# A change to a kernel

A Trainium2 kernel in raw Bass for eight cores. Each change is traced through the code before it is run; then its result is given, and at the end why.

## The inputs

From the reference program:

~~~python
D_MODEL = 1024
BATCH = 1
SEQ = 512
DEPTH = 2
N_Q_HEADS = 16
N_KV_HEADS = 2
HEAD_DIM = 64
Q_PER_KV = N_Q_HEADS // N_KV_HEADS
WINDOW = 128
ATTN_BLOCK = 128
ROPE_THETA = 500000.0
ROT_DIM = HEAD_DIM // 4
SGU_WIDTH = 1024
SGU_GROUPS = 8
SGU_GROUP_DIM = SGU_WIDTH // SGU_GROUPS
SGU_CHUNK = 128
FFN_DIM = 2816
CONV_WIDTH = 3
NORM_EPS = 1e-6
Q_END = N_Q_HEADS * HEAD_DIM
K_END = Q_END + N_KV_HEADS * HEAD_DIM
V_END = K_END + N_KV_HEADS * HEAD_DIM
Z_END = V_END + 2 * SGU_WIDTH
IN_COLS = Z_END + 2 * D_MODEL
kernel_name = "hybrid_gmlp_swa_sink_convffn_adaln"
_drawn_inputs = setup_inputs
def setup_inputs(seed: int = 0) -> dict:
    key = jax.random.key(seed)
    ks = jax.random.split(key, 24)
    L, D = DEPTH, D_MODEL
    nrm = lambda k, shape, s: jax.random.normal(k, shape, jnp.float32) * s
    offsets = jax.random.randint(ks[2], (BATCH, 1), 0, 2048, dtype=jnp.int32)
    return {
        "x": nrm(ks[0], (BATCH, SEQ, D), 1.0),
        "c": nrm(ks[1], (BATCH, D), 1.0),
        "positions": offsets + jnp.arange(SEQ, dtype=jnp.int32)[None, :],
        "ada_w": nrm(ks[3], (L, D, 6 * D), D ** -0.5),
        "ada_b": nrm(ks[4], (L, 6 * D), 0.02),
        "norm1_w": 1.0 + nrm(ks[5], (L, D), 0.05),
        "w_in": nrm(ks[6], (L, D, IN_COLS), D ** -0.5),
        "attn_sinks": nrm(ks[7], (L, N_Q_HEADS), 0.5),
        "sgu_ln_w": 1.0 + nrm(ks[8], (L, SGU_WIDTH), 0.05),
        "sgu_ln_b": nrm(ks[9], (L, SGU_WIDTH), 0.02),
        "sgu_w": nrm(ks[10], (L, SGU_GROUPS, SGU_CHUNK, SGU_CHUNK), SGU_CHUNK ** -0.5),
        "sgu_b": 1.0 + nrm(ks[11], (L, SGU_GROUPS, SGU_CHUNK), 0.05),
        "proj_a": nrm(ks[12], (L, SGU_WIDTH, D), SGU_WIDTH ** -0.5),
        "proj_b": nrm(ks[13], (L, N_Q_HEADS * HEAD_DIM, D), (N_Q_HEADS * HEAD_DIM) ** -0.5),
        "w_out": nrm(ks[14], (L, D, D), D ** -0.5),
        "norm2_w": 1.0 + nrm(ks[15], (L, D), 0.05),
        "ffn_w_gate": nrm(ks[16], (L, D, FFN_DIM), D ** -0.5),
        "ffn_w_up": nrm(ks[17], (L, D, FFN_DIM), D ** -0.5),
        "ffn_conv_w": nrm(ks[18], (L, CONV_WIDTH, FFN_DIM), CONV_WIDTH ** -0.5),
        "ffn_conv_b": nrm(ks[19], (L, FFN_DIM), 0.01),
        "ffn_w_down": nrm(ks[20], (L, FFN_DIM, D), FFN_DIM ** -0.5),
        "final_norm_w": 1.0 + nrm(ks[21], (D,), 0.05),
    }
def setup_inputs(seed=0):
    import zlib
    import numpy as np
    out = dict(_drawn_inputs(seed))
    spreads = {}
    factors = {'attn_sinks': 8.0, 'sgu_ln_w': 3.954, 'sgu_ln_b': 8.0, 'sgu_b': 2.833, 'ffn_conv_b': 8.0}
    for name, (base, spread) in spreads.items():
        noise = np.random.default_rng([zlib.crc32(name.encode()), seed]).standard_normal(out[name].shape)
        drawn = base * np.exp(spread * noise) if base else spread * noise
        out[name] = __import__('jax').numpy.asarray(drawn.astype(out[name].dtype))
    for name, factor in factors.items():
        out[name] = (out[name] * factor).astype(out[name].dtype)
    return out
~~~

## The kernel

This version passes the check below. Parts that the changes do not touch are left out, as marked.

~~~python
import math
from contextlib import ExitStack
import numpy as np
import concourse.bass as bass
from concourse import mybir
from concourse.alu_op_type import AluOpType as ALU
F32 = mybir.dt.float32
F32R = mybir.dt.float32r
I32 = mybir.dt.int32
ACT = mybir.ActivationFunctionType
P = 128
D = 1024
S = 512
DEPTH = 2
HEADS = 16
KV_HEADS = 2
HD = 64
ROT = HD // 4
WINDOW = 128
THETA = 500000.0
SGU = 1024
GROUPS = 8
CHUNK = 128
FFN = 2816
CONV = 3
EPS = 1e-6
DT = D // P
FT = FFN // P
Q_END = HEADS * HD
K_END = Q_END + KV_HEADS * HD
V_END = K_END + KV_HEADS * HD
U_END = V_END + SGU
Z_END = U_END + SGU
BC = 2 * P
CORES = 8
OWN = S // CORES
HALO = CONV - 1
COLS_X = OWN + DEPTH * (HALO + WINDOW)
# ... lines 39 to 41 left out
NI = [COLS_X - i for i in IN0]
NM = [COLS_X - m for m in MAIN0]
NO = [COLS_X - o for o in OUT0]
def rows_of(n):
    return [min(P, n - b) for b in range(0, n, P)]
KEY_ROWS = [rows_of(n) for n in NI]
Q_ROWS = [rows_of(n) for n in NM]
NM0, KB0 = NM[0], len(KEY_ROWS[0])
MIXES = sum(2 * len(q) for q in Q_ROWS)
MASKS = sum(len(q) for q in Q_ROWS)
C_IDENT = 0
C_VALID = C_IDENT + P
C_MASK = C_VALID + COLS_X
C_MIX = C_MASK + MASKS * 2 * P
C_END = C_MIX + MIXES * P
V_FREQ, V_SIGN, V_ROT, V_ADAB = range(4)
V_N1, V_N2, V_CW = (V_ADAB + n * DT for n in (6, 7, 8))
V_CB = V_CW + CONV * FT
V_LAYER = V_CB + FT - V_ADAB
V_FN = V_ADAB + DEPTH * V_LAYER
V_END_COLS = V_FN + DT
MAGIC = 1.5 * 2.0 ** 23
TWO_PI = 2.0 * math.pi
# ... lines 65 to 67 left out
PI_IN = float(np.nextafter(np.float32(math.pi), np.float32(0)))
NEG = -1.0e30
SEGS = [(k, min(k + DT, FT)) for k in range(0, FT, DT)]
ADA_GROUPS = 6 * DEPTH
ADA_FIRST = 2
ADA_TILES = (ADA_GROUPS - ADA_FIRST) * DT
SH1, SC1, G1, SH2, SC2, G2 = range(6)
RING, SPLIT, ADA_RING = 5, 4, 6
HI_AHEAD, LO_AHEAD = 3, 2
IDLE_SUM, IDLE_NORM = 6, 14
UNITS = [DT * len(q) for q in Q_ROWS]
HALVED = (("ZV", "G", "UP", "D"), ())
ADA_DOTS = {"U": (0, 1, 1, 1), "ZV": (2,) * 4, "GA": (3, 4, 3, 4), "GB": (4, 3, 4, 3), "PA": (2, 3, 2, 3),
            "PB": (2,) * 4, "G": (0, 0) + (0, 1) * 4 + (0,), "UP": (0,) + (1,) * 10, "D": (3, 3, 3, 0)}
class User:
    def __init__(self, kind, l, i, blocks):
        self.kind, self.l, self.i, self.blocks = kind, l, i, blocks
        self.steps = []
def schedule():
    users, blocks, tiles = [], [], []
    waiting = list(range(ADA_FIRST, ADA_GROUPS))
    def add(kind, l, i, parts=0, kts=(DT,)):
        mine = []
        for n in range(parts):
            mine.append(len(blocks))
            blocks.append((l, kind, i * parts + n if parts > 1 else i, kts[n % len(kts)]))
            dots = ADA_DOTS.get(kind, (0,) * 11)[i] if l == 0 else 0
            if kind == "D":
                dots = dots * (n + 1) // parts - dots * n // parts
            for _ in range(dots):
                tiles.append(len(blocks) - 1 + LO_AHEAD)
        users.append(User(kind, l, i, mine))
        if parts:
            add_sums(l)
    def add_sums(l):
        while waiting and len(tiles) >= DT * (waiting[0] - ADA_FIRST + 1) \
                and len(blocks) > tiles[DT * (waiting[0] - ADA_FIRST + 1) - 1]:
            users.append(User("ADA", l, waiting.pop(0), []))
    def add_norm(l, i):
        add("RMS", l, i)
        if i:
            add_sums(l)
        add("NORM", l, i)
    for l in range(DEPTH):
        add_norm(l, 2 * l)
        add("KV", l, 0, 1)
        for kind in ("U", "ZV", "Q"):
            for i in range(4):
                add(kind, l, i, 1)
        for i in range(4):
            add("MIX", l, i)
            add("GA", l, i, 1)
        for kind in ("GB", "PA", "PB", "O"):
            for i in range(4):
                add(kind, l, i, 1)
# ... lines 123 to 140 left out
        after = next(p for p, u in enumerate(users) if u.l == l and u.kind == "PB")
        spans.append(range(mine[0] - 1, max(mine[-1] + 1, after)))
    for p, u in enumerate(users):
        slots = range(2) if any(p in span for span in spans) else range(4)
        u.p, u.slot = p, None
        if u.kind not in ("NORM", "ADA"):
            u.slot = min(slots, key=lambda n: last_use[n])
            u.nth, u.prev = used[u.slot], last_use[u.slot]
            u.upper = used[2:]
            used[u.slot] += 1
            last_use[u.slot] = p
        u.t = counts.setdefault(("T", u.l), 0)
        u.aux = counts.setdefault("aux", 0)
        if u.kind in ("RMS", "MIX"):
            counts["aux"] += 1
        elif joined(u) or turned(u):
            counts[("T", u.l)] += 1
    return users, blocks, tiles
def halved(l, kind):
    return kind in HALVED[l]
def joined(u):
    return halved(u.l, u.kind) and u.kind in ("G", "UP")
def turned(u):
    return u.l == DEPTH - 1 and u.kind in ("UP", "D")
def upright(u):
    return u.kind == "ZV" and not halved(u.l, "ZV")
def put_off(u):
    return joined(u) and u.kind == "UP" and u.i < FT // 2 - 1
def parts_ahead(u, ahead):
    return [b + ahead for b in u.blocks] if u is not None else []
class Chain:
    def __init__(self, eng, sem):
        self.eng, self.sem, self.n = eng, sem, 0
    def count(self, ins):
        ins.then_inc(self.sem, 1)
        self.n += 1
    def link(self, ins):
        self.count(ins)
        self.eng.wait_ge(self.sem, self.n)
def trunk_kernel(nc, x, positions, consts, cols, cond, weights, ada0, ada, sinks, ln, mixw, mixb, out):
# ... lines 181 to 184 left out
    first_b = {(l, kind, i): b for b, (l, kind, i, _) in reversed(list(enumerate(blocks)))}
    pieces = [b for b, (l, kind, _, _) in enumerate(blocks) if halved(l, kind)]
    offsets = np.cumsum([0] + [P * kt * BC for _, _, _, kt in blocks]).tolist()
    def place(name, shape, dtype, offset):
        return nc.alloc_sbuf_tensor_at(name, shape, dtype, offset=offset)
    o = [192]
    def at(name, shape, dtype):
        t = place(name, shape, dtype, o[0])
        o[0] += -(-4 * int(np.prod(shape[1:])) // 32) * 32
        return t
    X = at("X", [P, DT, COLS_X], F32)
    shared = o[0]
    block_bytes = 4 * DT * BC
    h_at = o[0]
    o[0] += 4 * DT * 2 * NI[0]
    H = [place(f"H{l}", [P, DT, 2, NI[l]], F32R, h_at) for l in range(DEPTH)]
    mixers = o[0]
    HF, YS, YA, GA, GB, LN, MIXB, FF, VT, M = ([] for _ in range(10))
    for l in range(DEPTH):
        o[0] = mixers
        HF.append(at(f"HF{l}", [P, DT, NI[l]], F32))
        after_h = o[0]
        YS.append(at(f"YS{l}", [P, DT, NM[l]], F32))
        one = 4 * DT * NM[l]
        YA.append(place(f"YA{l}", [P, DT, NM[l]], F32, h_at))
        GA.append(place(f"GA{l}", [P, DT, NM[l]], F32, h_at + 2 * one))
        if l == 0:
            MIXB.append(place(f"MIXB{l}", [P, GROUPS, NM[l]], F32, h_at + one))
            LN.append(place(f"LN{l}", [P, 2, SGU], F32, h_at + 2 * one))
            assert 2 * one + 4 * 2 * SGU <= 4 * DT * 2 * NI[l]
        if halved(l, "D"):
            FF.append(place(f"FF{l}", [P, FT, 2, NO[l]], F32R, mixers))
        else:
            FF.append(place(f"FF{l}", [P, FT, NO[l]], F32, after_h))
        values = o[0]
        M.append(at(f"M{l}", [P, DT, NM[l]], F32))
        GB.append(at(f"GB{l}", [P, DT, NM[l]], F32))
        VT.append(place(f"VT{l}", [P, len(KEY_ROWS[l]), SGU], F32, values))
        o[0] = max(o[0], values + 4 * len(KEY_ROWS[l]) * SGU,
                   mixers + 4 * FT * 2 * NO[l] if halved(l, "D") else after_h + 4 * FT * NO[l])
        if l == 0:
            mixers_end = o[0]
    mixers_free, o[0] = o[0], mixers_end
    ln_at = o[0]
    LN.append(at("LN1", [P, 2, SGU], F32))
    MIXB.append(at("MIXB1", [P, GROUPS, NM[1]], F32))
    MIXW = at("MIXW", [P, GROUPS, CHUNK], F32)
    MWM = at("MWM", [P, 4, 2, CHUNK], F32)
    in_h = 4 * DT * 2 * NI[0] // (4 * D)
    ADA0 = [place(f"ADA0{j}", [P, D], F32, h_at + 4 * D * j if j < in_h else mixers + 4 * DT * NI[0] + 4 * D * (j - in_h))
            for j in range(ADA_FIRST * DT)]
    assert mixers + 4 * DT * NI[0] + 4 * D * (ADA_FIRST * DT - in_h) <= o[0] + 4 * DT * NM0
    CV = place("CV", [P, 2, 2, NO[0]], F32, o[0])
    QF = at("QF", [P, DT, NM0], F32)
    assert len(tiles) == ADA_TILES
    ada_at = o[0]
    ADA = at("ADA", [P, ADA_RING, D], F32)
    wh_at = o[0]
    WH = at("WH", [P, SPLIT, DT, BC], F32R)
    w_at, slot_from, ada_slots = [], [], []
    for n in range(RING):
        w_at.append(o[0])
        slot_from.append(None)
        o[0] += block_bytes
    last_down = first_b[(1, "KV", 0)] - 1
    for offset, end, after in ((h_at + 4 * DT * 2 * NI[1], h_at + 4 * DT * 2 * NI[0], first_b[(0, "UP", FT // 2 - 1)]),
                               (mixers_free, ln_at, last_down),
                               (wh_at, wh_at + SPLIT * block_bytes, pieces[-1]),
                               (ada_at, ada_at + 4 * ADA_RING * D, tiles[-1] - LO_AHEAD)):
        offset = -(-offset // 32) * 32
        while offset + block_bytes <= end:
            if offset >= ada_at and offset < ada_at + 4 * ADA_RING * D:
                ada_slots.append(len(w_at))
# ... lines 258 to 260 left out
    WS = [place(f"WS{n}", [P, DT, BC], F32, offset) for n, offset in enumerate(w_at)]
    WL = [place(f"WL{n}", [P, DT, BC], F32R, offset) for n, offset in enumerate(w_at)]
    w_slot, w_after, w_count = [], [], []
    for b in range(len(blocks)):
        slot = min((n for n, a in enumerate(slot_from) if a is None or a < b), key=lambda n: -1 if slot_from[n] is None else slot_from[n])
# ... lines 266 to 272 left out
        while w_after[b + 1] is None or w_after[b + 1] <= used - LO_AHEAD - 2:
            b += 1
        tile_load.append(b)
    COND = at("COND", [P, D], F32)
    ADA_SUM = at("ADA_SUM", [P, ADA_GROUPS * DT], F32)
    KP = at("KP", [P, KV_HEADS, NI[0]], F32)
    VF = at("VF", [P, KB0, P], F32)
    over = o[0]
    SM = at("SM", [P, 2, 2, 2 * P + 1], F32)
    PT = at("PT", [P, 2, 2, P], F32)
    VRAW = place("VRAW", [P, COLS_X], F32, over)
    FIN = place("FIN", [P, DT, OWN], F32, over)
    CROW = place("CROW", [P, D], F32, over)
    NAT = at("NAT", [P, P], F32)
    LOSB = at("LOSB", [P, 2, NM0], F32)
    POS, POSF = place("POS", [P, COLS_X], I32, o[0] - 4 * 2 * NM0), place("POSF", [P, COLS_X], F32, o[0])
    ACC = place("ACC", [P, COLS_X], F32, o[0])
    TMP = at("TMP", [P, 2, NM0], F32)
    T3 = place("T3", [P, COLS_X], F32, o[0])
    SQ = at("SQ", [P, 2, COLS_X], F32)
    RMS = at("RMS", [P, COLS_X], F32)
    COS = at("COS", [P, COLS_X], F32)
    SIN = at("SIN", [P, COLS_X], F32)
    CST = at("CST", [P, C_END], F32)
    COL = at("COL", [P, V_END_COLS], F32)
    ONES = at("ONES", [P, P], F32)
    MOD = at("MOD", [P, DEPTH, 6 * DT], F32)
    SINK = at("SINK", [P, DEPTH, DT, KV_HEADS], F32)
    WSC = at("WSC", [P, DT], F32)
    EPSC = at("EPSC", [P, 1], F32)
    ROOT = at("ROOT", [P, 1], F32)
    MX = at("MX", [P, 2, 2], F32)
    NMX = at("NMX", [P, 2, 2], F32)
    DEN = at("DEN", [P, 2, 2], F32)
    RDEN = at("RDEN", [P, 2, 2], F32)
    BN = at("BN", [P, KB0, 24], F32)
    MV = at("MV", [P, KB0, 2], F32)
    SD = at("SD", [P, KB0], F32)
    RSV = at("RSV", [P, KB0], F32)
    assert o[0] <= nc.sbuf_usable_end, (o[0], nc.sbuf_usable_end)
    IDENT = CST[:, C_IDENT:C_IDENT + P]
    def column(l, c):
        return COL[:, l * V_LAYER + c:l * V_LAYER + c + 1]
    def mod_cols(l, group):
        return MOD[:, l, group * DT:(group + 1) * DT]
    def attn_mask(l, qb):
        c = C_MASK + (l * len(Q_ROWS[0]) + qb) * 2 * P
        return CST[:, c:c + 2 * P]
    def mix_mask(l, qb, kb):
        c = C_MIX + (l * 2 * len(Q_ROWS[0]) + 2 * qb + kb) * P
        return CST[:, c:c + P]
    def unit(l, w):
        t, qb = divmod(w, len(Q_ROWS[l]))
        return t, qb, Q_ROWS[l][qb], KEY_ROWS[l][qb:qb + 2]
    UNIT0 = [sum(UNITS[:l]) for l in range(DEPTH)]
    with ExitStack() as ctx:
        def sem(name):
            return ctx.enter_context(nc.semaphore(name))
        PS = ctx.enter_context(nc.psum_tensor("PS", [P, 8, 512], F32))
        S_BANK, T_BANK, O_BANK = 4, 6, 7
        w_loaded = [sem(f"w_loaded{n}") for n in range(len(WS))]
        w_hi, w_lo, w_done = sem("w_hi"), sem("w_lo"), sem("w_done")
        bank_free = [sem(f"bank_free{n}") for n in range(4)]
        aux_done = sem("aux_done")
# ... lines 337 to 339 left out
        cond_in, cond_ready, ada0_sum, mod_ready = sem("cond_in"), sem("cond_ready"), sem("ada0_sum"), sem("mod_ready")
        ada_loaded = [sem(f"ada_loaded{n}") for n in range(ADA_RING)]
        ada_sum = sem("ada_sum")
        sq_ready, sq_added = sem("sq_ready"), sem("sq_added")
        xn_ready, wsc_ready = sem("xn_ready"), sem("wsc_ready")
        nt_scaled, h_pre, h_hi, h_plain, h_ready = sem("nt_scaled"), sem("h_pre"), sem("h_hi"), sem("h_plain"), sem("h_ready")
        k_rope, v_raw, v_trans = sem("k_rope"), sem("v_raw"), sem("v_trans")
        ln_var, ln_root, vn_ready = (sem(n) for n in ("ln_var", "ln_root", "vn_ready"))
        ln_in, mix_in, mw_ready = sem("ln_in"), sem("mix_in"), sem("mw_ready")
        y_ready = sem("y_ready")
        q_ready, s_ready, nm_ready, p_ready = sem("q_ready"), sem("s_ready"), sem("nm_ready"), sem("p_ready")
        pn_ready, pt_ready, pt_copied = sem("pn_ready"), sem("pt_ready"), sem("pt_copied")
        o_ready, ya_ready = sem("o_ready"), sem("ya_ready")
        m_ready = sem("m_ready")
        cv_pre, cv_silu, f_hi, f_ready = sem("cv_pre"), sem("cv_silu"), sem("f_hi"), sem("f_ready")
        cols_in, rest_in, const_in, masks_in, pos_in, x_in, sinks_in = (
            sem(n) for n in ("cols_in", "rest_in", "const_in", "masks_in", "pos_in", "x_in", "sinks_in"))
# ... lines 357 to 360 left out
        block = ctx.enter_context(nc.Block())
        def free(u):
            return bank_free[u.slot]
        def wait_freed(eng, u):
            eng.wait_ge(bank_free[u.slot], u.nth + 1)
        def wait_mod(eng, n):
            eng.wait_ge(mod_ready, groups.index(n) + 1)
        def user(kind, l, i):
            return by_name[kind, l, i]
        def result(u):
            if turned(u):
                return PS[:, 2 * u.slot + 1, 0:P].rearrange("p (a n) -> p a n", a=2)
            return PS[:, 2 * u.slot:2 * u.slot + 2, 0:NM[u.l]]
        def wait_result(eng, u):
            if joined(u):
                eng.wait_ge(t_sum, u.t + 1)
            elif turned(u):
                eng.wait_ge(t_turned, u.t + 1)
            else:
                eng.wait_ge(w_done, u.blocks[-1] + 1)
        def wait_loaded(eng, b):
            eng.wait_ge(w_loaded[w_slot[b]], 16 * w_count[b])
        def wait_lo(eng, b):
            eng.wait_ge(w_lo, pieces.index(b) + 1)
        def piece(b):
            return pieces.index(b) % SPLIT
        def wait_f(eng, l, i):
            if halved(l, "D"):
                eng.wait_ge(f_ready, FT // 2 * l + i + 1)
            else:
                wait_freed(eng, user("UP", l, i))
        def norm_start(nn):
            return OUT0[-1] if nn == 2 * DEPTH else IN0[nn // 2] if nn % 2 == 0 else MAIN0[nn // 2]
        def norm_aux(nn):
            return aux_of[("RMS", min(nn // 2, DEPTH - 1), nn)]
        @block.sync
        def _(sp):
            def load_weights(b):
                sp.dma_start(WS[w_slot[b]][:, 0:blocks[b][3]], weights[offsets[b]:offsets[b + 1]]
                             .rearrange("(p k n) -> p k n", p=P, k=blocks[b][3])).then_inc(w_loaded[w_slot[b]], 16)
            sp.dma_start(CROW[0:1, :], cond).then_inc(cond_in, 16)
            for k in range(DT):
                for j in (SC1 * DT + k, SH1 * DT + k):
                    sp.dma_start(ADA0[j][:], ada0[j]).then_inc(ada0_in[j], 16)
                if k == 1:
                    sp.dma_start(X[:], x).then_inc(x_in, 16)
                if k == DT // 2:
                    load_weights(0)
                    sp.dma_start(CST[:, 0:C_VALID], consts[:, 0:C_VALID]).then_inc(const_in, 16)
            for b, (l, kind, i, kt) in enumerate(blocks):
                if b == 0:
                    continue
                if (l, kind, i) == (0, "GA", 0):
                    sp.wait_ge(w_done, first_b[0, "ZV", 3] + 1)
                    sp.dma_start(LN[0][:], ln[0:1].to_broadcast([P, 2, SGU])).then_inc(ln_in, 16)
                    sp.dma_start(MIXB[0][:], mixb[0:1, :, 0:NM[0]].to_broadcast([P, GROUPS, NM[0]])).then_inc(mix_in, 16)
                    sp.dma_start(MIXW[:], mixw[0]).then_inc(mix_in, 16)
                if (l, kind, i, b) == (0, "D", 0, first_b[0, "D", 0]):
                    sp.wait_ge(w_done, first_b[0, "O", 3] + 1)
                    sp.wait_ge(mw_ready, 4)
                    sp.dma_start(LN[1][:], ln[1:2].to_broadcast([P, 2, SGU])).then_inc(ln_in, 16)
                    sp.dma_start(MIXB[1][:], mixb[1:2, :, 0:NM[1]].to_broadcast([P, GROUPS, NM[1]])).then_inc(mix_in, 16)
                    sp.dma_start(MIXW[:], mixw[1]).then_inc(mix_in, 16)
                for t in range(ADA_TILES):
                    if tile_load[t] == b:
                        if t >= ADA_RING:
                            sp.wait_ge(ada_sum, t - ADA_RING + 1)
                        sp.dma_start(ADA[:, t % ADA_RING], ada[t]).then_inc(ada_loaded[t % ADA_RING], 16)
                if w_after[b] is not None:
                    sp.wait_ge(w_done, w_after[b] + 1)
                if w_slot[b] in ada_slots and w_count[b] == 1:
                    sp.wait_ge(ada_sum, ADA_TILES)
                load_weights(b)
                if b == first_b[0, "U", 3]:
                    sp.dma_start(COL[:, V_N2:], cols[:, V_N2:]).then_inc(rest_in, 16)
                    sp.dma_start(CST[:, C_VALID:], consts[:, C_VALID:]).then_inc(masks_in, 16)
                    sp.dma_start(SINK[:].rearrange("p l t h -> p (l t h)"), sinks.to_broadcast([P, DEPTH * HEADS])).then_inc(sinks_in, 16)
            sp.wait_ge(fin_ready, DT)
            sp.dma_start(out, FIN[:]).then_inc(out_stored, 16)
            sp.wait_ge(out_stored, 16)
        @block.tensor
        def _(pe):
            mm = nc.tensor.matmul
            def take(u):
                if u.nth:
                    pe.wait_ge(bank_free[u.slot], u.nth)
            def second(u):
                if u is None:
                    return
                if u.kind == "KV":
                    pe.wait_ge(const_in, 16)
                    pe.wait_ge(v_raw, u.l + 1)
                    for kb, rows in enumerate(KEY_ROWS[u.l]):
                        ins = nc.tensor.transpose(PS[0:rows, 2 * u.slot + 1, kb * P:(kb + 1) * P],
                                                  VRAW[:, kb * P:kb * P + rows], IDENT)
                    ins.then_inc(v_trans, 1)
                elif upright(u):
                    pe.wait_ge(z_curved, u.i + 1)
                    for a in range(2):
                        for kb, rows in enumerate(KEY_ROWS[u.l]):
                            ins = nc.tensor.transpose(PS[0:rows, 2 * u.slot + a, BC + kb * P:BC + (kb + 1) * P],
                                                      CV[:, u.i % 2, a, kb * P:kb * P + rows], IDENT)
                    ins.then_inc(z_turned, 1)
                elif turned(u):
                    pe.wait_ge(n_copied, u.t + 1)
                    nc.tensor.transpose(PS[:, 2 * u.slot + 1, 0:P], NAT[:], IDENT).then_inc(t_turned, 1)
# ... lines 467 to 480 left out
            def transposes(l, w):
                t, qb, q, rows = unit(l, w)
                n = UNIT0[l] + w
                pe.wait_ge(pn_ready, n + 1)
                if n:
                    pe.wait_ge(pt_copied, n)
                for kb in range(2):
                    for h in range(KV_HEADS):
                        c = (2 * kb + h) * P
                        ins = nc.tensor.transpose(PS[0:rows[kb], T_BANK, c:c + q],
                                                  SM[0:q, n % 2, h, kb * P:kb * P + rows[kb]], IDENT[0:q, 0:q])
                ins.then_inc(pt_ready, 1)
# ... lines 493 to 506 left out
            def middle(u, before):
                second(before)
                for w in u.steps:
                    if 0 <= w - 2 < UNITS[u.l]:
                        transposes(u.l, w - 2)
                    if 0 <= w - 3 < UNITS[u.l]:
                        outputs(u.l, w - 3)
# ... lines 514 to 569 left out
            def idle_work(u, count):
                for _ in range(count):
                    mm(PS[:, 2 * u.slot + 1, 0:P], ONES[:], ONES[:], start=True, stop=True)
            def never(k):
                pass
# ... lines 575 to 582 left out
            for u in users:
# ... lines 584 to 593 left out
                if u.kind == "RMS":
# ... lines 595 to 604 left out
                    mm(PS[:, 2 * s, 0:n], ONES[:], SQ[:, 0, 0:n], start=False, stop=False)
                    mm(PS[:, 2 * s, 0:n], ONES[:], SQ[:, 1, 0:n], start=False, stop=True).then_inc(aux_done, 1)
                    if 0 < i < 2 * DEPTH:
                        idle_work(u, IDLE_NORM)
                elif u.kind == "KV":
                    plain(u, HF[l], 0, NI[l], lambda k: pe.wait_ge(h_plain, DT * l + k + 1), before)
                elif upright(u):
                    plain(u, HF[l], 0, NI[l], never, before)
                elif u.kind == "ZV":
# ... lines 614 to 618 left out
                    for kb, rows in enumerate(KEY_ROWS[l]):
# ... lines 620 to 623 left out
                            mm(dst, xh, WH[:, w, k, :], start=k == 0, stop=False)
                            mm(dst, xh, WL[w_slot[b]][:, k, :], start=False, stop=False)
                            ins = mm(dst, xl, WH[:, w, k, :], start=False, stop=k == DT - 1)
                        if kb == len(KEY_ROWS[l]) - 2:
                            middle(u, before)
                    ins.then_inc(w_done, 1)
                elif u.kind == "MIX":
                    pe.wait_ge(vn_ready, sum(len(r) for r in KEY_ROWS[:l + 1]))
                    pe.wait_ge(mw_ready, 4 * l + i + 1)
                    for g in range(2):
                        for qb, q in enumerate(Q_ROWS[l]):
                            for kb in range(2):
                                r = slice(0, KEY_ROWS[l][qb + kb])
                                ins = mm(PS[:, 2 * s + g, qb * P:qb * P + q], VT[l][r, qb + kb, (2 * i + g) * P:(2 * i + g + 1) * P],
                                         MWM[r, 2 * qb + kb, g, 0:q], start=kb == 0, stop=kb == 1)
                    ins.then_inc(aux_done, 1)
                    middle(u, before)
                elif u.kind in ("U", "Q", "GA", "GB"):
                    plain(u, HF[l], MAIN0[l] - IN0[l], NM[l], never, before)
                elif u.kind == "PA":
                    plain(u, YS[l], 0, NM[l], lambda k: pe.wait_ge(y_ready, 4 * l + k // 2 + 1) if i == 0 and k % 2 == 0 else None, before)
                elif u.kind == "PB":
                    if i == 0:
                        pe.wait_ge(ya_ready, UNIT0[l] + UNITS[l])
                    plain(u, YA[l], 0, NM[l], never, before)
                elif u.kind == "O":
                    plain(u, M[l], 0, NM[l], lambda k: pe.wait_ge(m_ready, 4 * l + k // 2 + 1) if i == 0 and k % 2 == 0 else None, before)
                elif turned(u) and u.kind == "UP":
                    by_rows(u, HF[l], OUT0[l] - IN0[l], never, before)
                elif turned(u):
                    by_rows(u, FF[l], 0, lambda k: wait_f(pe, l, k // 2) if i == 0 and k % 2 == 0 else None, before)
                elif u.kind in ("G", "UP"):
                    c0 = MAIN0[l] if u.kind == "G" or halved(l, "UP") else OUT0[l]
# ... lines 657 to 665 left out
        def _(act):
            A = nc.scalar.activation
            def hi(b):
                if b >= len(blocks):
                    return
                kt = blocks[b][3]
                if b not in pieces:
                    return
                wait_loaded(act, b)
                if pieces.index(b) >= SPLIT:
                    act.wait_ge(w_done, pieces[pieces.index(b) - SPLIT] + 1)
                A(WH[:, piece(b), 0:kt], WS[w_slot[b]][:, 0:kt], ACT.Copy).then_inc(w_hi, 1)
            def squares(nn, k):
                c0 = norm_start(nn)
                if k >= 2:
                    act.wait_ge(sq_added, nn * (DT - 2) + k - 1)
                A(SQ[:, k % 2, 0:COLS_X - c0], X[:, k, c0:], ACT.Square).then_inc(sq_ready, 1)
# ... lines 683 to 702 left out
            def consume(u):
# ... lines 704 to 709 left out
                elif u.kind == "NORM":
# ... lines 711 to 714 left out
                    if i % 2 == 0:
                        if i:
                            wait_mod(act, 6 * l + SH1)
                        for k in range(DT):
                            if not i:
                                act.wait_ge(ada0_sum, 2 * k + 2)
                                act.wait_ge(wsc_ready, k + 1)
                            act.wait_ge(xn_ready, DT * l + k + 1)
                            A(HF[l][:, k], HF[l][:, k], ACT.Identity, bias=mod_cols(l, SH1)[:, k:k + 1],
                              scale=WSC[:, k:k + 1]).then_inc(h_plain, 1)
                    else:
                        for k in range(DT):
                            act.wait_ge(h_pre, k + 1)
                            A(H[l][:, k, 0, c0 - IN0[l]:], HF[l][:, k, c0 - IN0[l]:], ACT.Copy).then_inc(h_hi, 1)
                elif u.kind == "KV" and halved(l, "ZV"):
                    for k in range(DT):
                        act.wait_ge(h_plain, DT * l + k + 1)
                        A(H[l][:, k, 0, :], HF[l][:, k], ACT.Copy).then_inc(h_hi, 1)
                elif u.kind == "ZV" and not upright(u):
                    act.wait_ge(w_done, u.blocks[0] + 1)
                    for kb, rows in enumerate(KEY_ROWS[l]):
                        ins = A(VT[l][0:rows, kb, i * BC:(i + 1) * BC],
                                PS[0:rows, 2 * u.slot + kb // 2, (kb % 2) * BC:(kb % 2 + 1) * BC], ACT.Gelu)
                    ins.then_inc(free(u), 1)
                elif u.kind == "U":
                    wait_result(act, u)
                    A(YS[l][:, two], result(u), ACT.Gelu).then_inc(free(u), 1)
                elif u.kind == "Q" and i == 0:
                    act.wait_ge(ln_var, l + 1)
                    A(SD[:], MV[:, :, 1], ACT.Sqrt, bias=EPSC[:, 0:1]).then_inc(ln_root, 1)
                elif u.kind in ("GA", "GB"):
                    wait_result(act, u)
                    if u.kind == "GB" and i == 0:
                        act.wait_ge(y_ready, 4 * (l + 1))
                    A((GA if u.kind == "GA" else GB)[l][:, two, 0:n], result(u), ACT.Tanh, scale=0.5).then_inc(free(u), 1)
                elif u.kind in ("O", "D"):
                    wait_freed(act, u)
# ... lines 752 to 765 left out
            def late(u):
                if u is not None and u.kind in ("G", "UP"):
                    n = NO[u.l]
                    c = CV[:, u.i % 2, :, 0:n]
                    wait_freed(act, u)
                    if u.kind == "G":
                        A(c, c, ACT.Silu).then_inc(cv_silu, 1)
                    elif halved(u.l, "D"):
                        A(FF[u.l][:, 2 * u.i:2 * u.i + 2, 0, 0:n], c, ACT.Copy).then_inc(f_hi, 1)
            def exponentials(l, w):
                t, qb, q, rows = unit(l, w)
                n, kw = UNIT0[l] + w, sum(rows)
                act.wait_ge(nm_ready, n + 1)
                for h in range(KV_HEADS):
                    c = SM[0:q, n % 2, h, 0:kw + 1]
                    ins = A(c, c, ACT.Exp, bias=NMX[0:q, n % 2, h:h + 1], accum_out=DEN[0:q, n % 2, h:h + 1])
                ins.then_inc(p_ready, 1)
            def prob_copy(l, w):
                t, qb, q, rows = unit(l, w)
                n = UNIT0[l] + w
                act.wait_ge(pt_ready, n + 1)
                if n:
                    act.wait_ge(o_ready, n)
                for kb in range(2):
                    src = PS[0:rows[kb], T_BANK, 2 * kb * P:2 * (kb + 1) * P].rearrange("p (h q) -> p h q", h=2)
                    ins = A(PT[0:rows[kb], kb, :, 0:q], src[:, :, 0:q], ACT.Copy)
                ins.then_inc(pt_copied, 1)
            def attn_out(l, w):
                t, qb, q, rows = unit(l, w)
                n = UNIT0[l] + w
                act.wait_ge(o_ready, n + 1)
                A(YA[l][:, t, qb * P:qb * P + q], PS[:, O_BANK, 0:q], ACT.Copy).then_inc(ya_ready, 1)
# ... lines 798 to 845 left out
        def _(dve):
# ... lines 847 to 849 left out
            def lo(b):
                if b >= len(blocks):
                    return
                kt = blocks[b][3]
                if b in pieces:
                    dve.wait_ge(w_hi, pieces.index(b) + 1)
                    v.tensor_tensor(WL[w_slot[b]][:, 0:kt], WS[w_slot[b]][:, 0:kt], WH[:, piece(b), 0:kt],
                                    ALU.subtract).then_inc(w_lo, 1)
                for t in range(ADA_TILES):
                    if tiles[t] == b:
                        ada_dot(t)
            def ada_dot(t):
                tile, n = ADA[:, t % ADA_RING], ADA_FIRST * DT + t
                dve.wait_ge(ada_loaded[t % ADA_RING], 16 * (t // ADA_RING + 1))
                v.tensor_tensor_reduce(tile, tile, COND[:], 1.0, 0.0, ALU.mult, ALU.add,
                                       accum_out=ADA_SUM[:, n:n + 1]).then_inc(ada_sum, 1)
            def add_square(nn, k):
                m = COLS_X - norm_start(nn)
                dve.wait_ge(sq_ready, nn * DT + k + 1)
                if k == 0:
                    if nn:
                        dve.wait_ge(aux_done, norm_aux(nn - 1) + 1)
                    v.tensor_copy(ACC[:, 0:m], SQ[:, 0, 0:m]).then_inc(sq_added, 1)
                else:
                    dve.wait_ge(sq_added, nn * (DT - 2) + k)
                    v.tensor_tensor(ACC[:, 0:m], ACC[:, 0:m], SQ[:, k % 2, 0:m], ALU.add).then_inc(sq_added, 1)
            def norm_tile(u, k):
                l, c0 = u.l, norm_start(u.i)
                tile = HF[l][:, k, c0 - IN0[l]:]
                if u.i % 2:
                    v.scalar_tensor_tensor(tile, X[:, k, c0:], WSC[:, k:k + 1], RMS[:, 0:COLS_X - c0],
                                           ALU.mult, ALU.mult).then_inc(nt_scaled, 1)
                else:
                    v.tensor_tensor(tile, X[:, k, c0:], RMS[:, 0:COLS_X - c0], ALU.mult).then_inc(xn_ready, 1)
            def norm_ahead(u):
                second = u.i % 2
                wait_mod(dve, 6 * u.l + 3 * second + 1)
                weight = COL[:, u.l * V_LAYER + (V_N2 if second else V_N1):][:, 0:DT]
                if u.i == 1:
                    dve.wait_ge(rest_in, 16)
                link(v.scalar_tensor_tensor(WSC[:], mod_cols(u.l, 3 * second + 1), 1.0, weight, ALU.add, ALU.mult))
# ... lines 891 to 909 left out
                def shift_valid(k):
                    tile = HF[l][:, k, c0 - IN0[l]:]
                    dve.wait_ge(nt_scaled, DT * l + k + 1)
                    v.scalar_tensor_tensor(tile, tile, mod_cols(l, SH2)[:, k:k + 1], CST[:, C_VALID + c0:C_VALID + COLS_X],
                                           ALU.add, ALU.mult).then_inc(h_pre if whole else h_ready, 1)
# ... lines 915 to 923 left out
            def add_halves(u):
                if joined(u):
                    n = NM[u.l]
                    dve.wait_ge(t_copied, u.t + 1)
                    r = PS[:, 2 * u.slot:2 * u.slot + 2, 0:n]
                    v.tensor_tensor(r, r, LOSB[:, :, 0:n], ALU.add).then_inc(t_sum, 1)
            def rotate(src, c0, rot, dst):
                half = ROT // 2
                n = COLS_X - c0
                v.stream_shuffle(rot, src, [(p + half) % ROT if p < ROT else p for p in range(32)])
                cos, sin = COS[:, c0:], SIN[:, c0:]
                if len(src.shape) == 3:
                    cos, sin = (t.rearrange("p (o n) -> p o n", o=1).to_broadcast([P, 2, n]) for t in (cos, sin))
                return v.tensor_tensor(dst, src, cos, ALU.mult), sin
            def consume(u):
# ... lines 939 to 999 left out
                elif u.kind == "Q":
# ... lines 1001 to 1007 left out
                    ins, sin = rotate(result(u), MAIN0[l], rot, q)
                    ins.then_inc(free(u), 1)
                    wait_freed(dve, u)
                    link(v.tensor_tensor(rot, rot, sin, ALU.mult))
                    v.tensor_tensor(q, q, rot, ALU.add).then_inc(q_ready, 1)
                    if i == 0:
                        dve.wait_ge(ln_root, l + 1)
                        link(v.reciprocal(RSV[:], SD[:]))
                        dve.wait_ge(ln_in, 16 * (l + 1))
                    if i < len(KEY_ROWS[l]):
                        layer_norm(l, i)
                elif u.kind == "MIX":
                    dve.wait_ge(aux_done, u.aux + 1)
                    dve.wait_ge(mix_in, 32 * (l + 1))
                    if i == 0:
                        wait_freed(dve, user("U", l, 3))
                        dve.wait_ge(q_ready, 4 * (l + 1))
                    if 4 * l + i:
                        dve.wait_ge(y_ready, 4 * l + i)
                    y = TMP[:, :, 0:n]
                    v.tensor_tensor(y, PS[:, 2 * s:2 * s + 2, 0:n], MIXB[l][:, two, 0:n], ALU.add).then_inc(free(u), 1)
                    wait_freed(dve, u)
                    v.tensor_tensor(YS[l][:, two], y, YS[l][:, two], ALU.mult).then_inc(y_ready, 1)
                elif u.kind in ("PA", "PB"):
                    g = (GA if u.kind == "PA" else GB)[l]
                    wait_result(dve, u)
                    wait_freed(dve, user("GA" if u.kind == "PA" else "GB", l, i))
                    v.scalar_tensor_tensor(g[:, two, 0:n], g[:, two, 0:n], 1.0, result(u), ALU.add, ALU.mult).then_inc(free(u), 1)
                    if u.kind == "PB":
                        wait_freed(dve, u)
                        v.tensor_tensor(M[l][:, two], GA[l][:, two, 0:n], GB[l][:, two, 0:n], ALU.add).then_inc(m_ready, 1)
                elif u.kind in ("O", "D"):
                    mixer = u.kind == "O"
# ... lines 1041 to 1076 left out
            def layer_norm(l, kb):
                r = KEY_ROWS[l][kb]
                vt = VT[l][0:r, kb, :]
                link(v.scalar_tensor_tensor(vt, vt, MV[0:r, kb, 0:1], LN[l][0:r, 0, :], ALU.subtract, ALU.mult))
                v.scalar_tensor_tensor(vt, vt, RSV[0:r, kb:kb + 1], LN[l][0:r, 1, :], ALU.mult, ALU.add).then_inc(vn_ready, 1)
# ... lines 1082 to 1110 left out
            def normalise(l, w):
                t, qb, q, rows = unit(l, w)
                n, kw = UNIT0[l] + w, sum(rows)
                dve.wait_ge(p_ready, n + 1)
                link(v.reciprocal(RDEN[0:q, n % 2, :], DEN[0:q, n % 2, :]))
                for h in range(KV_HEADS):
                    c = SM[0:q, n % 2, h, 0:kw]
                    ins = v.tensor_scalar(c, c, RDEN[0:q, n % 2, h:h + 1], None, ALU.mult)
                ins.then_inc(pn_ready, 1)
# ... lines 1120 to 1185 left out
        def _(pool):
            g_ = nc.gpsimd
            chain = Chain(pool, pool_chain)
            link = chain.link
            def mix_weights(l, i):
                if i == 0:
                    pool.wait_ge(masks_in, 16)
                    pool.wait_ge(mix_in, 32 * (l + 1))
                if i or l:
                    pool.wait_ge(aux_done, aux_of[("MIX", l if i else l - 1, (i - 1) % 4)] + 1)
                for qb, q in enumerate(Q_ROWS[l]):
                    for kb in range(2):
                        r = KEY_ROWS[l][qb + kb]
                        ins = g_.tensor_tensor(MWM[0:r, 2 * qb + kb, :, 0:q], MIXW[0:r, 2 * i:2 * i + 2, 0:q],
                                              mix_mask(l, qb, kb)[0:r, 0:q].rearrange("p (o q) -> p o q", o=1)
                                              .to_broadcast([r, 2, q]), ALU.mult)
                ins.then_inc(mw_ready, 1)
            g_.memset(KP[HD:P, 0, :], 0.0).then_inc(kp_zero, 1)
            pool.wait_ge(kp_zero, 1)
            g_.memset(KP[0:HD, 1, :], 0.0).then_inc(kp_zero, 1)
            pool.wait_ge(kp_zero, 2)
            for b, (l, kind, i, kt) in enumerate(blocks):
                if (kind, i) == ("Q", 1):
                    mix_weights(l, 0)
                elif kind == "GA" and i < 3:
                    mix_weights(l, i + 1)
def core_constants(core):
    c = np.zeros((P, C_END), np.float32)
# ... lines 1214 to 1229 left out
def rotation_columns():
    inv = (np.float32(THETA) ** (-np.arange(0, ROT, 2, dtype=np.float32) / np.float32(ROT))).astype(np.float32)
    d = np.arange(P) % HD
    freq = np.where(d < ROT, inv[d % (ROT // 2)], 0.0)
    sign = np.where(d < ROT // 2, -1.0, np.where(d < ROT, 1.0, 0.0))
    return np.stack([freq, sign, np.where(d < ROT, -2.0, 0.0)], axis=1).astype(np.float32)
def by_column(a):
    return np.ascontiguousarray(np.asarray(a).reshape(-1, P).T)
# ... lines 1238 to 1241 left out
    for l, kind, i, kt in schedule()[1]:
# ... lines 1243 to 1251 left out
        elif kind in ("GA", "GB"):
# ... lines 1253 to 1260 left out
        elif kind in ("G", "UP"):
# ... lines 1262 to 1268 left out
def kernel(**inputs):
# ... lines 1270 to 1288 left out
    for core in range(CORES):
# ... lines 1290 to 1295 left out
        mixw, mixb = [], []
# ... lines 1297 to 1310 left out
    args = [nc.dram_tensor(n, in_maps[0][n].shape, mybir.dt.from_np(in_maps[0][n].dtype), kind="ExternalInput").ap()
            for n in order]
    args.append(nc.dram_tensor("out", (P, DT, OWN), F32, kind="ExternalOutput").ap())
# ... lines 1314 to 1318 left out
~~~

## The check

Each version is built for the chip and then run in the instruction-level simulator with its race detector on. The run must end, and the outputs must be finite and agree with the reference within bounds. A version can fail by a data race, a semaphore race, a deadlock, NaN or inf, wrong values, a read of memory that it has not written, or a refusal by the build. The simulator fills memory that was never written with NaN and refuses most reads of bytes that still belong to an earlier tile.

## Change 1, to the kernel above

~~~diff
--- before.py
+++ after.py
@@ -72,7 +72,7 @@
 ADA_FIRST = 2
 ADA_TILES = (ADA_GROUPS - ADA_FIRST) * DT
 SH1, SC1, G1, SH2, SC2, G2 = range(6)
-RING, SPLIT, ADA_RING = 5, 4, 6
+RING, SPLIT, ADA_RING = 6, 4, 6
 HI_AHEAD, LO_AHEAD = 3, 2
 IDLE_SUM, IDLE_NORM = 6, 14
 UNITS = [DT * len(q) for q in Q_ROWS]
@@ -113,6 +113,9 @@
         add("KV", l, 0, 1)
         for kind in ("U", "ZV", "Q"):
             for i in range(4):
+                if kind == "Q" and i < 2:
+                    for n in range(2):
+                        add("TAB", l, 2 * i + n)
                 add(kind, l, i, 1)
         for i in range(4):
             add("MIX", l, i)
@@ -151,7 +154,7 @@
             last_use[u.slot] = p
         u.t = counts.setdefault(("T", u.l), 0)
         u.aux = counts.setdefault("aux", 0)
-        if u.kind in ("RMS", "MIX"):
+        if u.kind in ("RMS", "MIX", "TAB"):
             counts["aux"] += 1
         elif joined(u) or turned(u):
             counts[("T", u.l)] += 1
@@ -208,10 +211,9 @@
         one = 4 * DT * NM[l]
         YA.append(place(f"YA{l}", [P, DT, NM[l]], F32, h_at))
         GA.append(place(f"GA{l}", [P, DT, NM[l]], F32, h_at + 2 * one))
-        if l == 0:
-            MIXB.append(place(f"MIXB{l}", [P, GROUPS, NM[l]], F32, h_at + one))
-            LN.append(place(f"LN{l}", [P, 2, SGU], F32, h_at + 2 * one))
-            assert 2 * one + 4 * 2 * SGU <= 4 * DT * 2 * NI[l]
+        MIXB.append(place(f"MIXB{l}", [P, GROUPS, NM[l]], F32, h_at + one))
+        LN.append(place(f"LN{l}", [P, 2, SGU], F32, h_at + 2 * one))
+        assert 2 * one + 4 * 2 * SGU <= 4 * DT * 2 * NI[l]
         if halved(l, "D"):
             FF.append(place(f"FF{l}", [P, FT, 2, NO[l]], F32R, mixers))
         else:
@@ -225,9 +227,9 @@
         if l == 0:
             mixers_end = o[0]
     mixers_free, o[0] = o[0], mixers_end
-    ln_at = o[0]
-    LN.append(at("LN1", [P, 2, SGU], F32))
-    MIXB.append(at("MIXB1", [P, GROUPS, NM[1]], F32))
+    ROWS = at("ROWS", [P, 2 * SGU // 4 + 2 * NM0], F32)
+    PICK = at("PICK", [P, 4, P], F32)
+    VF = at("VF", [P, KB0, P], F32)
     MIXW = at("MIXW", [P, GROUPS, CHUNK], F32)
     MWM = at("MWM", [P, 4, 2, CHUNK], F32)
     in_h = 4 * DT * 2 * NI[0] // (4 * D)
@@ -248,7 +250,7 @@
         o[0] += block_bytes
     last_down = first_b[(1, "KV", 0)] - 1
     for offset, end, after in ((h_at + 4 * DT * 2 * NI[1], h_at + 4 * DT * 2 * NI[0], first_b[(0, "UP", FT // 2 - 1)]),
-                               (mixers_free, ln_at, last_down),
+                               (mixers_free, mixers_end, last_down),
                                (wh_at, wh_at + SPLIT * block_bytes, pieces[-1]),
                                (ada_at, ada_at + 4 * ADA_RING * D, tiles[-1] - LO_AHEAD)):
         offset = -(-offset // 32) * 32
@@ -276,7 +278,6 @@
     COND = at("COND", [P, D], F32)
     ADA_SUM = at("ADA_SUM", [P, ADA_GROUPS * DT], F32)
     KP = at("KP", [P, KV_HEADS, NI[0]], F32)
-    VF = at("VF", [P, KB0, P], F32)
     over = o[0]
     SM = at("SM", [P, 2, 2, 2 * P + 1], F32)
     PT = at("PT", [P, 2, 2, P], F32)
@@ -310,6 +311,7 @@
     SD = at("SD", [P, KB0], F32)
     RSV = at("RSV", [P, KB0], F32)
     assert o[0] <= nc.sbuf_usable_end, (o[0], nc.sbuf_usable_end)
+    print("SLACK", nc.sbuf_usable_end - o[0], len(w_at))
     IDENT = CST[:, C_IDENT:C_IDENT + P]
     def column(l, c):
         return COL[:, l * V_LAYER + c:l * V_LAYER + c + 1]
@@ -345,7 +347,7 @@
         nt_scaled, h_pre, h_hi, h_plain, h_ready = sem("nt_scaled"), sem("h_pre"), sem("h_hi"), sem("h_plain"), sem("h_ready")
         k_rope, v_raw, v_trans = sem("k_rope"), sem("v_raw"), sem("v_trans")
         ln_var, ln_root, vn_ready = (sem(n) for n in ("ln_var", "ln_root", "vn_ready"))
-        ln_in, mix_in, mw_ready = sem("ln_in"), sem("mix_in"), sem("mw_ready")
+        rows_in, pick_set, mix_in, mw_ready = sem("rows_in"), sem("pick_set"), sem("mix_in"), sem("mw_ready")
         y_ready = sem("y_ready")
         q_ready, s_ready, nm_ready, p_ready = sem("q_ready"), sem("s_ready"), sem("nm_ready"), sem("p_ready")
         pn_ready, pt_ready, pt_copied = sem("pn_ready"), sem("pt_ready"), sem("pt_copied")
@@ -398,6 +400,11 @@
             def load_weights(b):
                 sp.dma_start(WS[w_slot[b]][:, 0:blocks[b][3]], weights[offsets[b]:offsets[b + 1]]
                              .rearrange("(p k n) -> p k n", p=P, k=blocks[b][3])).then_inc(w_loaded[w_slot[b]], 16)
+            def load_rows(l):
+                n = 2 * SGU // 4
+                sp.dma_start(ROWS[0:4, 0:n], ln[l].rearrange("a (b n) -> (a b) n", b=2)).then_inc(rows_in, 16)
+                sp.dma_start(ROWS[0:4, n:n + 2 * NM[l]].rearrange("p (g n) -> p g n", g=2),
+                             mixb[l, :, 0:NM[l]].rearrange("(a g) n -> a g n", g=2)).then_inc(rows_in, 16)
             sp.dma_start(CROW[0:1, :], cond).then_inc(cond_in, 16)
             for k in range(DT):
                 for j in (SC1 * DT + k, SH1 * DT + k):
@@ -410,16 +417,15 @@
             for b, (l, kind, i, kt) in enumerate(blocks):
                 if b == 0:
                     continue
-                if (l, kind, i) == (0, "GA", 0):
-                    sp.wait_ge(w_done, first_b[0, "ZV", 3] + 1)
-                    sp.dma_start(LN[0][:], ln[0:1].to_broadcast([P, 2, SGU])).then_inc(ln_in, 16)
-                    sp.dma_start(MIXB[0][:], mixb[0:1, :, 0:NM[0]].to_broadcast([P, GROUPS, NM[0]])).then_inc(mix_in, 16)
+                if (l, kind, i) == (0, "ZV", 1):
+                    sp.wait_ge(ada0_sum, ADA_FIRST * DT)
+                    load_rows(0)
+                if (l, kind, i) == (0, "Q", 0):
                     sp.dma_start(MIXW[:], mixw[0]).then_inc(mix_in, 16)
                 if (l, kind, i, b) == (0, "D", 0, first_b[0, "D", 0]):
                     sp.wait_ge(w_done, first_b[0, "O", 3] + 1)
                     sp.wait_ge(mw_ready, 4)
-                    sp.dma_start(LN[1][:], ln[1:2].to_broadcast([P, 2, SGU])).then_inc(ln_in, 16)
-                    sp.dma_start(MIXB[1][:], mixb[1:2, :, 0:NM[1]].to_broadcast([P, GROUPS, NM[1]])).then_inc(mix_in, 16)
+                    load_rows(1)
                     sp.dma_start(MIXW[:], mixw[1]).then_inc(mix_in, 16)
                 for t in range(ADA_TILES):
                     if tile_load[t] == b:
@@ -627,6 +633,17 @@
                         if kb == len(KEY_ROWS[l]) - 2:
                             middle(u, before)
                     ins.then_inc(w_done, 1)
+                elif u.kind == "TAB":
+                    if i == 0:
+                        pe.wait_ge(rows_in, 32 * (l + 1))
+                        pe.wait_ge(pick_set, 1)
+                    for a in range(2):
+                        row, c0, n = (2 * i + a, 0, 2 * SGU // 4) if i < 2 else (2 * i + a - 4, 2 * SGU // 4, 2 * NM[l])
+                        ins = mm(PS[:, 2 * s + a, 0:n], PICK[0:4, row, :], ROWS[0:4, c0:c0 + n], start=True, stop=True)
+                    ins.then_inc(aux_done, 1)
+                    second(before)
+                    before = None
+                    continue
                 elif u.kind == "MIX":
                     pe.wait_ge(vn_ready, sum(len(r) for r in KEY_ROWS[:l + 1]))
                     pe.wait_ge(mw_ready, 4 * l + i + 1)
@@ -735,6 +752,14 @@
                     for kb, rows in enumerate(KEY_ROWS[l]):
                         ins = A(VT[l][0:rows, kb, i * BC:(i + 1) * BC],
                                 PS[0:rows, 2 * u.slot + kb // 2, (kb % 2) * BC:(kb % 2 + 1) * BC], ACT.Gelu)
+                    ins.then_inc(free(u), 1)
+                elif u.kind == "TAB":
+                    act.wait_ge(aux_done, u.aux + 1)
+                    if i < 2:
+                        ins = A(LN[l][:, i].rearrange("p (a n) -> p a n", a=2), PS[:, 2 * u.slot:2 * u.slot + 2, :], ACT.Copy)
+                    else:
+                        ins = A(MIXB[l][:, 4 * i - 8:4 * i - 4, :].rearrange("p (a g) n -> p a (g n)", a=2),
+                                PS[:, 2 * u.slot:2 * u.slot + 2, 0:2 * n], ACT.Copy)
                     ins.then_inc(free(u), 1)
                 elif u.kind == "U":
                     wait_result(act, u)
@@ -1013,13 +1038,15 @@
                     if i == 0:
                         dve.wait_ge(ln_root, l + 1)
                         link(v.reciprocal(RSV[:], SD[:]))
-                        dve.wait_ge(ln_in, 16 * (l + 1))
+                        wait_freed(dve, user("TAB", l, 0))
+                        wait_freed(dve, user("TAB", l, 1))
                     if i < len(KEY_ROWS[l]):
                         layer_norm(l, i)
                 elif u.kind == "MIX":
                     dve.wait_ge(aux_done, u.aux + 1)
-                    dve.wait_ge(mix_in, 32 * (l + 1))
                     if i == 0:
+                        wait_freed(dve, user("TAB", l, 2))
+                        wait_freed(dve, user("TAB", l, 3))
                         wait_freed(dve, user("U", l, 3))
                         dve.wait_ge(q_ready, 4 * (l + 1))
                     if 4 * l + i:
@@ -1190,7 +1217,7 @@
             def mix_weights(l, i):
                 if i == 0:
                     pool.wait_ge(masks_in, 16)
-                    pool.wait_ge(mix_in, 32 * (l + 1))
+                    pool.wait_ge(mix_in, 16 * (l + 1))
                 if i or l:
                     pool.wait_ge(aux_done, aux_of[("MIX", l if i else l - 1, (i - 1) % 4)] + 1)
                 for qb, q in enumerate(Q_ROWS[l]):
@@ -1204,6 +1231,9 @@
             pool.wait_ge(kp_zero, 1)
             g_.memset(KP[0:HD, 1, :], 0.0).then_inc(kp_zero, 1)
             pool.wait_ge(kp_zero, 2)
+            pool.wait_ge(const_in, 16)
+            pool.wait_ge(ada0_sum, ADA_FIRST * DT)
+            g_.tensor_copy(PICK[0:4], IDENT[0:4, 0:4].rearrange("p (r o) -> p r o", o=1).to_broadcast([4, 4, P])).then_inc(pick_set, 1)
             for b, (l, kind, i, kt) in enumerate(blocks):
                 if (kind, i) == ("Q", 1):
                     mix_weights(l, 0)
~~~

### Trace

1. The hunks, in order:
   - `RING` 5 to 6, one more 8192-byte weight slot.
   - `schedule` adds users `TAB` 0,1 before Q0 and 2,3 before Q1. They own no blocks but count in `aux`.
   - `MIXB`/`LN` of both layers now sit at `h_at + one` and `h_at + 2 * one`. `LN1` and `MIXB1` are removed. `ROWS`, `PICK` and the moved `VF` follow `mixers_end`, and `ln_at` becomes `mixers_end`.
   - A `print`.
   - `ln_in` is replaced by `rows_in` and `pick_set`.
   - SP gets `load_rows`, and `MIXW` loads before Q0.
   - PE gets the TAB matmuls, and ACT the TAB copies.
   - DVE waits on TAB frees. Pool waits `mix_in` at 16 per layer and writes `PICK`.

2. Space. `IN0`, `MAIN0` and `OUT0` are not printed. With `COLS_X = 324`, the natural values are NI = 324, 194; NM = 196, 66; NO = 194, 64.
   - `X` ends at 192 + 10368 = 10560, and `H` ends at 31296 (`mixers`).
   - `mixers_end` is 31296 + 34144 = 65440.
   - ROWS 3616 gives 69056, PICK 2048 gives 71104, VF 1536 gives 72640, MIXW 4096 gives 76736, MWM gives 80832.
   - QF gives 87104, ADA 111680, WH 144448, six ring slots 193600, COND 197696, ADA_SUM 198080, KP 200672.
   - SM gives 204800, PT 206848, NAT 207360, LOSB 208928, TMP 210496, SQ 213088.
   - RMS, COS and SIN at 1312 each give 217024. CST 7968 gives 224992, COL 1280 gives 226272, ONES 226784.
   - MOD, SINK and the small tiles end at 227904.

   The old total is 3552 less, 224352, and it passed. The Trainium skill's SBUF page puts 224 KiB (229376) active. 227904 is 1472 below that. The same page's approximate 208 KiB after scratch cannot be this kernel's limit, because the old total exceeds it. The exact `sbuf_usable_end` is unseen, so a small risk stays open.

3. Does `ADA0` still fit its assert? `in_h` is 5, so eleven tiles start at 41664 and end at 86720. The bound is 80832 + 6272 = 87104. It holds, and ADA at 87104 is not touched.

4. ADA0 now lies under ROWS, PICK, VF and MIXW. Can a new write reach a live ADA0 tile?
   - ROWS: SP has `sp.wait_ge(ada0_sum, ADA_FIRST * DT)`, value 16, before `load_rows(0)`. ACT's last wait is `2 * k + 2` = 16, so 16 is the full count.
   - MIXW comes later on SP, behind the same wait.
   - PICK: Pool waits for 16 too.
   - VF is filled from layer 0's KV result. Its matmuls wait `h_plain` up to 8, which follows `ada0_sum` 16.

   All four are ordered.

5. Can SP hang at that wait? It stands before block ZV1. The ADA0 tiles and COND's input are issued before the block loop, and blocks 0 to 5 load first. Nothing behind the wait feeds `ada0_sum` in the printed lines.

6. DMA shapes. `ln[l]` is [2,1024] and becomes [4,512]: rows 0,1 the weight halves, rows 2,3 the bias halves. `mixb[l]` is [8,NM] and becomes [4,2,NM], against ROWS columns 512 to 904 (644 in layer 1). Both SBUF sides step partitions in dim 0 only. `rows_in` reaches 32 then 64, and PE waits 32(l+1), the full count of both transfers. Layer 1's reload waits for `w_done` of O3, after all layer 0 TAB matmuls, which complete in program order by the TensorE page.

7. PICK. The copy makes `PICK[p, r, :] = IDENT[p, r]` on partitions 0 to 3, in SBUF, legal for Pool. `const_in` 16 covers IDENT's 128 columns. The matmul contracts K=4, giving output row m equal to `ROWS[row]` on every partition. Both operands are written on exactly partitions 0:4. Widths are 512 and 392 or 132, at most one bank each, with `start=True` per bank.

8. Unpacking. TAB0 uses rows 0,1 into `LN[:,0]` and TAB1 rows 2,3 into `LN[:,1]`, as [P,2,512]. TAB2 uses `2 * i + a - 4` = 0,1 into groups 0:4; TAB3 uses 2,3 into groups 4:8. Row r carries groups 2r and 2r+1, matching `(a g)`. ACT's `n` is set in omitted lines; its GA branch uses it as the result width, NM.

9. Do LN0/MIXB0 overwrite H0 while ZV reads it? LN0 spans `h_at` +12544 to +20736, all inside H0. ACT waits for the TAB's `aux_done`, and PE issues TAB after ZV3. PE completion order ends those reads first. For layer 1, `halved` is empty, so H1 is unused. LN1 spans +4224 to +12416, and MIXB1 +2112 to +4224, above YA1 (0 to 2112). The late weight slot starts at +12416, so they only touch at the edge. Old H0 readers (layer 0's G/UP) precede layer 1 on PE.

10. GA1 now aliases LN1 at +4224. Can Tanh overwrite an LN row still being read? MIX0 on PE waits `vn_ready` for all key rows of the layer (3, then 5), and GA0's matmul follows it. ACT's Tanh waits for that `w_done`. Layer norms are therefore finished. MIXB1 is not under GA1.

11. DVE visibility. `wait_freed(dve, user("TAB", l, 0))` and TAB1 precede `layer_norm`; TAB2 and TAB3 precede the first MIX add. ACT's increment is on the second-argument copy itself, so it signals completion. The removed `mix_in` wait on DVE guarded only MIXB. Pool's 16(l+1) now matches one MIXW DMA per layer; the second is issued after `mw_ready` 4.

12. Banks and cycles. Each TAB gets a slot, `nth` and one `free` increment. Running ZV0..3 on slots a,b,c,d puts TAB0 on a, TAB1 on b, Q0 on c and TAB2 on d, each after its predecessor's release. PE does `second(before)` after its matmuls, so ZV3's transposes in layer 1 still happen before Q0. ACT handles TAB0 and TAB1 before Q0's `ln_var` wait, and DVE's wait for them in Q0 needs nothing later. No cycle shows.

13. The TAB branch calls `second(before)` and not `middle`, so attention transposes and outputs given to a TAB would be lost. How `steps` and `spans` are built is left out, as is the head of the PE loop with `take`. It cannot be decided from the printed lines.

14. Weighing. No printed line yields a race, a bad value or an unwritten read. The riskiest new access is ACT's write of LN/MIXB over H0, closed by `act.wait_ge(aux_done, u.aux + 1)` behind ZV3 on PE. Residual doubts are the 1472-byte margin and the unseen step assignment. The forecast is a pass.

Verdict before the run: it passes the check (chance of passing: 77 in 100).

### Result

The version passed the check.

## Why change 1 passed

A near version failed with a data race:

~~~text
RaceCondition: Single-core race (core 0)
WRITE(PICK_73) without proper synchronization with prior op WRITE(ADA011_88) which is DVE instruction #28, but this WRITE is only synchronized with DVE instructions through #0.
Prior Instruction I-5989 : DVE TENSOR_TENSOR_REDUCE wait:S[ada0_in11]>=16 out=[dt.float32@ADA011_88_set:[[1024, 128], [1, 1024]], dt.float32@ADA_SUM_130_set+11:[[96, 128], [1, 1]]] in=[dt.float32@ADA011_88_set:[[1024, 128], [1, 1024]], dt.float32@COND_129_set:[[1024, 128], [1, 1024]], dt.float32@COL_149_set+14:[[315, 128], [1, 1]], 1] isa_opcode=174 verify=True op_name=TENSOR_TENSOR_REDUCE rd1_en=True subdim=0 shape=CustomDveShape.TTSS imm2=0.0 row=1 perf_max=0 stateful=False 
[cut]
~~~

From that version to this one:

~~~diff
--- before.py
+++ after.py
@@ -418,5 +418,6 @@
                 if b == 0:
                     continue
-                if (l, kind, i) == (0, "U", 2):
+                if (l, kind, i) == (0, "ZV", 1):
+                    sp.wait_ge(ada0_sum, ADA_FIRST * DT)
                     load_rows(0)
                 if (l, kind, i) == (0, "Q", 0):
@@ -1227,10 +1228,11 @@
                                               .to_broadcast([r, 2, q]), ALU.mult)
                 ins.then_inc(mw_ready, 1)
-            pool.wait_ge(const_in, 16)
-            g_.tensor_copy(PICK[0:4], IDENT[0:4, 0:4].rearrange("p (r o) -> p r o", o=1).to_broadcast([4, 4, P])).then_inc(pick_set, 1)
             g_.memset(KP[HD:P, 0, :], 0.0).then_inc(kp_zero, 1)
             pool.wait_ge(kp_zero, 1)
             g_.memset(KP[0:HD, 1, :], 0.0).then_inc(kp_zero, 1)
             pool.wait_ge(kp_zero, 2)
+            pool.wait_ge(const_in, 16)
+            pool.wait_ge(ada0_sum, ADA_FIRST * DT)
+            g_.tensor_copy(PICK[0:4], IDENT[0:4, 0:4].rearrange("p (r o) -> p r o", o=1).to_broadcast([4, 4, P])).then_inc(pick_set, 1)
             for b, (l, kind, i, kt) in enumerate(blocks):
                 if (kind, i) == ("Q", 1):
~~~

The change lays `ROWS`, `PICK` and `VF` over bytes that `ADA0` tiles fill at the start of the kernel; `MIXW`, which it shifts and loads earlier, already lay over such bytes. DVE reads and rewrites each of those tiles in its first dot products, so any new writer must come after them.

In the near version Pool waited only for `const_in` before copying into `PICK`. The message names `WRITE(PICK_73)` against DVE's `TENSOR_TENSOR_REDUCE` writing `ADA011_88`, and says the copy was ordered with DVE only through instruction 0. `const_in` counts a DMA and says nothing about DVE.

The version here puts `pool.wait_ge(ada0_sum, ADA_FIRST * DT)` in front of the copy. The value is 2 * 8 = 16, one for each tile: ACT's own wait `2 * k + 2` also ends at 16. The same wait on SP precedes `load_rows(0)`, and because SP issues in program order it covers the later `MIXW` load too. The near version issued `load_rows(0)` at block U2 without that wait; likely a second race, but the message names only the `PICK` pair.

The rule is from the message and the code: two accesses to the same bytes from different engines, at least one of them a write, need a semaphore chain between them. The later overlap, `LN[0]` over `H[0]`, is held by `act.wait_ge(aux_done, u.aux + 1)` on a matmul that PE issues after ZV3; the Trainium skill's TensorE page says matmuls complete in program order.

On a chip. No chip run of this version is shown, and a pass in the simulator leaves that open.

The trace in hindsight. The forecast was right, and step 4 decided it: it asked whether a new write reaches a live `ADA0` tile and closed `PICK` and `ROWS` with the wait for 16.

The count in step 5 holds: KV is block 0, U0 to U3 are 1 to 4, ZV0 is 5 and ZV1 is 6. Step 9 is loosely worded in "`halved` is empty": `halved` is a function, and the empty tuple is `HALVED[1]`.

The sizes and offsets in steps 2, 3, 6, 7, 9 and 10 rest on guessed values of `IN0`, `MAIN0` and `OUT0`. Steps 8, 12 and 13 lean on left-out lines. The pass settles the space doubt of step 2 and, for the simulator, the steps doubt of step 13.

To carry over. When a change places new buffers over bytes used by an early phase, list every writer of the new buffers, on each engine and DMA queue, and check that each is ordered after the early phase's last access, by a wait for its full count or by a semaphore chain that follows it (as `VF` is through `h_plain`), not merely behind an input such as `const_in` that says nothing about that phase.
